# A change to a kernel

A Trainium2 kernel in Tile for eight cores. Each change is traced through the code before it is run; then its result is given, and at the end why.

## The inputs

From the reference program:

~~~python
D_MODEL = 1024
BATCH = 1
SEQ = 512
DEPTH = 2
GRID_W = 64
EPS = 1e-6
Q_BLOCK = 128
ROPE_THETA = 10000.0
NEG_INF = -1e30
N_GROUPS = 4
GROUP_WIDTH = D_MODEL // N_GROUPS
MIX_WIDTH = N_GROUPS * GROUP_WIDTH
D_FF = 256 * ((8 * D_MODEL // 3 + 255) // 256)
NA_HEAD_DIM = 64
NA_HEADS = GROUP_WIDTH // NA_HEAD_DIM
NA_KH = 8
NA_KW = 16
MLA_HEADS = 4
MLA_V = GROUP_WIDTH // MLA_HEADS
MLA_NOPE = 64
MLA_ROPE = 32
MLA_Q_RANK = D_MODEL // 4
MLA_KV_RANK = D_MODEL // 8
DIFF_HEADS = 4
DIFF_V = GROUP_WIDTH // DIFF_HEADS
DIFF_QK = DIFF_V // 2
GQA_HEADS = 4
GQA_KV_HEADS = 2
GQA_DIM = GROUP_WIDTH // GQA_HEADS
T5_BUCKETS = 32
T5_MAX_DIST = 128
A_IN = 3 * NA_HEADS * NA_HEAD_DIM
B_IN = MLA_Q_RANK + MLA_KV_RANK + MLA_ROPE
C_IN = 3 * DIFF_HEADS * DIFF_V
D_IN = (GQA_HEADS + 2 * GQA_KV_HEADS) * GQA_DIM
IN_WIDTH = A_IN + B_IN + C_IN + D_IN
IN_SPLITS = [A_IN, A_IN + B_IN, A_IN + B_IN + C_IN]
kernel_name = 'hybrid_parallel_heads_encoder'
~~~

The reference program's inputs, by name, type and shape, before any split over the cores:

~~~text
x: bfloat16 [1, 512, 1024]
ffn1_norm: bfloat16 [2, 1024]
ffn1_w_gate: bfloat16 [2, 1024, 2816]
ffn1_w_up: bfloat16 [2, 1024, 2816]
ffn1_w_down: bfloat16 [2, 2816, 1024]
mix_norm: bfloat16 [2, 1024]
w_in: bfloat16 [2, 1024, 2464]
na_q_norm: bfloat16 [2, 64]
na_k_norm: bfloat16 [2, 64]
na_rpb: bfloat16 [2, 4, 15, 31]
na_beta: bfloat16 [2, 256]
mla_q_lat_norm: bfloat16 [2, 256]
mla_w_uq: bfloat16 [2, 256, 384]
mla_kv_lat_norm: bfloat16 [2, 128]
mla_w_ukv: bfloat16 [2, 128, 512]
mla_q_norm: bfloat16 [2, 96]
mla_k_norm: bfloat16 [2, 96]
mla_beta: bfloat16 [2, 256]
diff_q_norm: bfloat16 [2, 32]
diff_k_norm: bfloat16 [2, 32]
diff_lambda: bfloat16 [2, 4, 32]
diff_subln: bfloat16 [2, 64]
gqa_q_norm: bfloat16 [2, 64]
gqa_k_norm: bfloat16 [2, 64]
gqa_beta: bfloat16 [2, 256]
w_out: bfloat16 [2, 1024, 1024]
ffn2_norm: bfloat16 [2, 1024]
ffn2_w_gate: bfloat16 [2, 1024, 2816]
ffn2_w_up: bfloat16 [2, 1024, 2816]
ffn2_w_down: bfloat16 [2, 2816, 1024]
final_norm: bfloat16 [2, 1024]
t5_bias: bfloat16 [32, 4]
~~~

## The kernel

This version passes the check below. Parts that the changes do not touch are left out, as marked.

~~~python
import math
from contextlib import ExitStack
import ml_dtypes
import numpy as np
import concourse.bass as bass
import concourse.tile as tile
from concourse import mybir
BF = mybir.dt.bfloat16
F32 = mybir.dt.float32
HF = mybir.dt.float16
AF = mybir.ActivationFunctionType
ALU = mybir.AluOpType
AX = mybir.AxisListType
GROUPS = [list(range(8))]
EPS = 1e-6
DEPTH = 2
FS = 352
FT = [(0, 128), (128, 128), (256, 96)]
OV, OL, INW = 1536, 2304, 2720
BLOCKS = [(1952, 2464, 512), (0, 512, 0), (1184, 1696, 1024), (768, 1184, OL), (512, 768, OV), (1696, 1952, OV + 256)]
# ... lines 21 to 45 left out
def _tables():
# ... lines 47 to 49 left out
    mla = np.zeros((8, 4, 32, 2, 2, 32), np.float32)
    gqa = np.zeros((8, 4, 32, 2, 2, 64), np.float32)
    inv = np.exp(-math.log(10000.0) * np.arange(0, 32, 2, dtype=np.float32) / 32).astype(np.float32)
    for r in range(8):
# ... lines 54 to 57 left out
        for qt in range(2):
# ... lines 59 to 70 left out
        ):
            mla[r, :, :, :, cs] = v.reshape(2, 32, 32).transpose(1, 0, 2)[None]
# ... lines 73 to 79 left out
    mla = np.stack([mla * np.float32(96**0.5), mla], 5)
# ... lines 81 to 83 left out
    red = [same / 256]
    for tt in range(2):
        red.append((p[:, None] % 32 == 16 * tt + p[None] % 16).astype(np.float32) / 4)
    sel = np.zeros((128, 2, 32), np.float32)
    for tt in range(2):
        sel[p, tt, 16 * tt + p % 16] = 0.5
    return dict(
        onehot=onehot, flags=flags, mask=mask, sel=sel, blk=same / 1024, red=np.stack(red, 1),
        mla=mla.reshape(8, 128, 256), gqa=gqa.reshape(8, 128, 512),
    )
def kernel(tc: tile.TileContext, ins: dict, outs: list) -> None:
# ... lines 95 to 100 left out
    c_mla = f32c("c_mla", T["mla"])
    c_gqa = f32c("c_gqa", T["gqa"])
    c_blk = f32c("c_blk", T["blk"])
    c_red = f32c("c_red", T["red"])
    c_sel = nc.inline_tensor(_bf(T["sel"]), name="c_sel")
    c_id = nc.inline_tensor(_bf(np.eye(128)), name="c_ident")
    d5 = nc.dram_tensor("d5_rows", [128 * 2048], BF)
    dna = [nc.dram_tensor(f"dna_rows{l}", [128 * 3072], BF) for l in range(DEPTH)]
    pid = nc.sync.partition_id()
    es = ExitStack()
    with es:
        W = es.enter_context(tc.sbuf_pool(name="W", bufs=1))
        K = es.enter_context(tc.sbuf_pool(name="K", bufs=1))
        wk = es.enter_context(tc.sbuf_pool(name="wk", bufs=2))
        w1 = es.enter_context(tc.sbuf_pool(name="w1", bufs=1))
        PG = es.enter_context(tc.psum_pool(name="PG", bufs=3))
        PD = es.enter_context(tc.psum_pool(name="PD", bufs=2))
        PM = es.enter_context(tc.psum_pool(name="PM", bufs=3))
        def psum(pool, shape, dt, tag):
            return pool.tile(shape, dt, name=tag, tag=tag)
        def behind(*engines):
            st = ExitStack()
            for e in engines:
                prev = next((i for i in reversed(nc.cur_bb.bb.instructions) if i.engine == e), None)
                if prev is not None:
                    st.enter_context(tc.issue_after(prev))
            return st
        PE, DVE, ACT, POOL = (
            mybir.EngineType.PE, mybir.EngineType.DVE, mybir.EngineType.Activation, mybir.EngineType.Pool,
# ... lines 130 to 132 left out
        gate = []
        def wload(dst, src, depth=2):
            i = nc.sync.dma_start(out=dst, in_=src)
            while gate:
                tc.add_manual_dep(i.ins, gate.pop().ins.name, SYNC, reason="bulk loads stay out of the exchanges' way")
            if len(inflight) >= depth:
                tc.add_manual_dep(i.ins, inflight[-depth].ins.name, SYNC, reason="bulk loads in flight")
            inflight.append(i)
        def load_ffn(l, w):
            g = W.tile([128, 8, FS], BF, name=f"wg{l}{w}", tag="wg", bufs=2)
            u = W.tile([128, 8, FS], BF, name=f"wu{l}{w}", tag="wu", bufs=2)
            d = W.tile([128, 3, 1024], BF, name=f"wd{l}{w}", tag="wd", bufs=2)
            def go():
                for t, key in ((g, f"ffn{w}_w_gate"), (u, f"ffn{w}_w_up")):
                    src = ins[key][l].rearrange("(k p) f -> p k f", k=8)
                    for j in range(2):
                        wload(t[:, 4 * j : 4 * j + 4, :], src[:, 4 * j : 4 * j + 4, :], 2 if l or w == 2 else 4)
                        if l == j == 0 and w == 1 and t is g:
# ... lines 151 to 157 stand in the diff
        def load_mix(l):
            wi = W.tile([128, 8, INW], BF, name="w_in_sb", tag="w_in_sb")
            uq = W.tile([128, 2, 384], BF, name="w_uq_sb", tag="w_uq_sb")
            ukv = W.tile([128, 512], BF, name="w_ukv_sb", tag="w_ukv_sb")
            def go(blocks, depth=2):
                src = ins["w_in"][l].rearrange("(k p) f -> p k f", k=8)
                for a, b, o in blocks:
                    for j in range(2):
                        wload(wi[:, 4 * j : 4 * j + 4, o : o + b - a], src[:, 4 * j : 4 * j + 4, a:b], depth)
                        for _ in range(3):
                            next(early, None)
            def go_dup():
                two = lambda o: wi[:, :, o : o + 128].rearrange("p k (i x) -> p k i x", i=2)
                one = lambda o: wi[:, :, o : o + 64].unsqueeze(2).to_broadcast([128, 8, 2, 64])
# ... lines 172 to 178 left out
            def go_out(depth=2):
                wo = M[1] = W.tile([128, 8, 1024], BF, name="w_out_sb", tag="w_out_sb")
# ... lines 181 to 185 left out
            M = [wi, None, uq, ukv, go, go_up, go_out, go_dup]
            return M
        ld = lambda dst, src: nc.sync.dma_start(out=dst, in_=src)
        xb = wk.tile([128, 2, 256], BF, name="xb", tag="xg0", bufs=1)
# ... lines 190 to 194 left out
        ident = K.tile([128, 128], BF, name="ident")
        blk = K.tile([128, 128], F32, name="blk")
        ld(blk[:], c_blk[:])
        grow = K.tile([16, 128], BF, name="grow")
        F = {}
        F[0, 1] = load_ffn(0, 1)
        F[0, 1][3]()
# ... lines 202 to 210 stand in the diff
        nc.vector.memset(mh[:], -0.5)
        sel = K.tile([128, 2, 32], BF, name="sel")
        wm = K.tile([128, 2], BF, name="wm")
        for i, v in enumerate((1 / 256, 1 / 128)):
            nc.vector.memset(wm[:, i : i + 1], v)
        cE = K.tile([128, 5], F32, name="cE")
        for i, v in enumerate((64 * EPS, 32 * EPS, 96 * EPS, 1.0, EPS)):
            nc.vector.memset(cE[:, i : i + 1], v)
        G2 = w1.tile([64, 128], BF, name="grow2")
        nc.vector.memset(G2[:], 1.0)
        fl = K.tile([128, 2], F32, name="fl")
        mk = K.tile([128, 2, 64], BF, name="mk")
        red = K.tile([128, 3, 128], F32, name="red")
        oh = w1.tile([32, 1024], BF, name="oh", tag="oh")
        t5 = w1.tile([32, 1], BF, name="t5")
        rm = w1.tile([128, 2, 2, 2, 32], F32, name="rm")
        rg = w1.tile([128, 2, 2, 2, 64], F32, name="rg", tag="rg")
        gm = w1.tile([128, 2, 2, DEPTH, 32], BF, name="gm")
        gg = w1.tile([128, 2, 2, DEPTH, 64], BF, name="gg")
        rp = w1.tile([128, DEPTH, 465], BF, name="rp")
        lp = w1.tile([128, DEPTH, 4, 32], BF, name="lp")
        gf = K.tile([128, DEPTH, 256], BF, name="gf")
        def early_loads():
            ld(sel[:], c_sel[:])
            ld(t5[:], ins["t5_bias"][:, :])
# ... lines 236 to 243 left out
            yield ld(
                G2[48:56, 0:64], ins["diff_subln"][:, :].unsqueeze(1).to_broadcast([2, 4, 64])
            )
            yield g2(48, 8, 64, 64, ins["gqa_beta"].rearrange("l (h d) -> (l h) d", d=64))
            for i, qk in enumerate("qk"):
                yield g2(56 + 2 * i, 2, 0, 64, ins[f"na_{qk}_norm"][:, :])
                yield ld(
                    G2[56 + 2 * i : 58 + 2 * i, 64:128].rearrange("l (m f) -> l m f", m=2),
                    ins[f"diff_{qk}_norm"][:, :].unsqueeze(1).to_broadcast([2, 2, 32]),
                )
                yield g2(60 + 2 * i, 2, 0, 64, ins[f"mla_{qk}_norm"][:, 0:64])
            for i, qk in enumerate("qk"):
                yield ld(gm[:, 0, i], ins[f"mla_{qk}_norm"][:, 64:96].unsqueeze(0).to_broadcast([128, DEPTH, 32]))
                yield ld(gg[:, 0, i], ins[f"gqa_{qk}_norm"][:, :].unsqueeze(0).to_broadcast([128, DEPTH, 64]))
        early = early_loads()
        def rope_loads():
            ld(rm[:], c_mla[bass.ds(pid, 1), :, :].rearrange("o p (h s i f) -> (o p) h s i f", h=2, s=2, i=2))
            ld(rg[:], c_gqa[bass.ds(pid, 1), :, :].rearrange("o p (h s i f) -> (o p) h s i f", h=2, s=2, i=2))
# ... lines 262 to 266 left out
        def bias_loads():
            ld(fl[:], c_flags[bass.ds(pid, 1), :, :].rearrange("o b x -> (o b) x"))
            ld(oh[:], c_oh[bass.ds(pid, 1), :, :].rearrange("o b x -> (o b) x"))
            ld(rp[:], ins["na_rpb"].rearrange("l o a b -> o l (a b)").to_broadcast([128, DEPTH, 465]))
        def late_loads():
            ld(mk[:], c_mask[bass.ds(pid, 1), :, :, :].rearrange("o p q c -> (o p) q c"))
            ld(lp[:], ins["diff_lambda"][:, :, :].unsqueeze(0).to_broadcast([128, DEPTH, 4, 32]))
            for c in range(4):
                ld(
                    gf[32 * c : 32 * c + 32],
                    ins["final_norm"][:, 256 * c : 256 * c + 256].unsqueeze(0).to_broadcast([32, DEPTH, 256]),
                )
        def gc(name, l):
            o, n = {"ffn1": (8 * l, 8), "mix": (16 + 8 * l, 8), "ffn2": (32 + 8 * l, 8), "lat": (48 + 3 * l, 3),
                    "y0": (56 + 4 * l, 4), "y1": (64 + 4 * l, 4)}[name]
            return gcol[:, o : o + n]
        gx = K.tile([128, DEPTH, 2], F32, name="gx")
        nlam = K.tile([128, DEPTH], F32, name="nlam")
        B5 = K.tile([128, 2, 512], BF, name="B5")
        BN = [K.tile([128, 2, 512], BF, name=f"BN{l}") for l in range(DEPTH)]
        MTa = K.tile([128, DEPTH, 2, 2, 2, 32], HF, name="MT")
        GTa = K.tile([128, DEPTH, 2, 2, 2, 64], HF, name="GT")
        MT = [MTa[:, l] for l in range(DEPTH)]
        GT = [GTa[:, l] for l in range(DEPTH)]
        sT = [K.tile([128, 8, 96], HF, name=f"sT{h}") for h in range(2)]
        sM = K.tile([96, 8, 2, 48], HF, name="sM")
        pads = [w1.tile([128, 15, 128], BF, name=f"pad{l}", tag=f"pad{l}") for l in range(DEPTH)]
        frow = w1.tile([128, 1024], BF, name="frow", tag="frow")
# ... lines 295 to 299 left out
        def setup_pads(l):
            if True:
                rv = rp[:, l, :].rearrange("p (a b) -> p a b", a=15)
                nc.vector.tensor_scalar(pads[l][:, :, 48:79], rv, fl[:, 0:1], None, op0=ALU.mult)
# ... lines 304 to 311 stand in the diff
                nc.scalar.copy(frow[:, 512 * j : 512 * j + 512], fp[:])
        def scratch_write(l):
            ld(
                bass.AP(tensor=dna[l], offset=0, ap=[[16 * 3072 + 128, 8], [3073, 16], [1, 1920]]),
# ... lines 316 to 319 left out
        raws = {}
        def scratch_read(l):
            raws[l] = w1.tile([128, 2, 512], BF, name=f"rawN{l}", tag=f"pad{l}")
            for qt in range(2):
                ld(
                    raws[l][:, qt].rearrange("p (r c) -> p r c", r=8),
                    bass.AP(tensor=dna[l], offset=7 * 128 + 63 - 32 * qt, ap=[[3072, 128], [128, 8], [1, 64]]),
                )
            if l == 0:
                raws["5"] = w1.tile([128, 2, 512], BF, name="raw5", tag="frow")
                ld(raws["5"][:], bass.AP(tensor=d5, offset=511, ap=[[2048, 128], [-32, 2], [1, 512]]))
        def setup_gains():
            gps = psum(PM, [128, 64], BF, "m")
            nc.tensor.transpose(gps[:], G2[:], ident[0:64, 0:64])
            nc.vector.tensor_copy(gcol[:, 16:80], gps[:])
            for i, r, p0, p1, s in (
                (0, 56, 0, 64, 8.0), (0, 56, 64, 128, 32**0.5), (1, 60, 0, 64, 96**0.5), (1, 60, 64, 128, 1.0),
            ):
                nc.vector.scalar_tensor_tensor(
                    gx[p0:p1, :, i], gcol[p0:p1, 16 + r : 18 + r], s, gcol[p0:p1, 18 + r : 20 + r], op0=ALU.mult, op1=ALU.mult
                )
            for l in range(DEPTH):
                y1 = gc("y1", l)[0:64]
                nc.vector.tensor_scalar(y1, y1, 0.2 + 0.6 * math.exp(-0.3 * l), None, op0=ALU.mult)
        def setup_ropes():
            for i in range(2):
                for cs in range(2):
                    for tab, gn, rt, w in ((MTa, gm, rm, 32), (GTa, gg, rg, 64)):
                        nc.vector.tensor_tensor(
                            tab[:, :, :, cs, i, :], rt[:, :, cs, i, :].unsqueeze(1).to_broadcast([128, DEPTH, 2, w]),
                            gn[:, cs, i].unsqueeze(2).to_broadcast([128, DEPTH, 2, w]), op=ALU.mult,
# ... lines 351 to 355 left out
        def setup_na(l):
            for qt in range(2):
                for hf in range(2):
                    mv = mk[:, qt, 32 * hf : 32 * hf + 32].rearrange("p (t a) -> p t a", t=2)
                    nc.vector.tensor_tensor(
                        in_order(BN[l], qt, hf), keys(raws[l], qt, hf), mv.unsqueeze(2).to_broadcast([128, 2, 8, 16]), op=ALU.add
                    )
        def setup_b5():
            for qt in range(2):
                for hf in range(2):
                    nc.scalar.copy(in_order(B5, qt, hf), keys(raws["5"], qt, hf))
        def setup_lam():
            pr = w1.tile([128, DEPTH, 2, 32], F32, name="lpr")
            lv = lp[:].rearrange("p l (i j) f -> p l i j f", j=2)
            nc.vector.tensor_tensor(pr[:], lv[:, :, :, 0, :], lv[:, :, :, 1, :], op=ALU.mult)
            ls = w1.tile([128, DEPTH, 2], F32, name="ls")
            nc.vector.tensor_reduce(ls[:], pr[:], axis=AX.X, op=ALU.add)
            le = w1.tile([128, DEPTH, 2], F32, name="le")
            nc.scalar.activation(le[:], ls[:], AF.Exp)
            for l in range(DEPTH):
                li = 0.8 - 0.6 * math.exp(-0.3 * l)
                nc.vector.scalar_tensor_tensor(
                    nlam[:, l : l + 1], le[:, l, 1:2], -li, le[:, l, 0:1], op0=ALU.add, op1=ALU.subtract
# ... lines 379 to 381 left out
        def rsqrt_act(dst, src, n):
            t = wk.tile([128, n], F32, name="lnv", tag=f"lnv{n}")
            nc.scalar.activation(t[:], src, AF.Ln)
            nc.scalar.activation(dst, t[:], AF.Exp, scale=-0.5)
        def act_set(name):
            tc.keep_in_program_order(nc.scalar.preload_act_table_set(name))
        def warm(n):
            wp = psum(PM, [128, 128], F32, "m")
            for _ in range(n):
                nc.tensor.matmul(wp[:], idh[:], idh[:], start=True, stop=True)
        nst, r1, c1 = {}, {}, {}
        def n_sq(h, x=None, col=0, gain=None):
            x = xr[h][:] if x is None else x
            ss = wk.tile([128, 2], F32, name="ss", tag=f"ss{h}")
            sq = wk.tile([128, 256], F32, name="sq", tag="sq")
            nc.scalar.activation(sq[:], x, AF.Square, accum_out=ss[:, 0:1])
            nst[h] = dict(ss=ss, x=x)
            if gain is not None:
                xg = wk.tile([128, 256], F32, name="xg", tag=f"xg{h}", bufs=1)
                nc.vector.tensor_tensor(xg[:], x, gain, op=ALU.mult)
                sg = wk.tile([128, 256], F32, name="sgx", tag="sq")
                nc.scalar.activation(sg[:], xg[:], AF.Square, accum_out=ss[:, 1:2])
                nst[h]["xg"] = xg
        def n_mm(h, n=1):
            mp = psum(PM, [128, 2], F32, "m")
            nc.tensor.matmul(mp[:, 0:n], blk[:], nst[h]["ss"][:, 0:n], start=True, stop=True)
            return mp
        def n_ss(h):
            xg = nst[h].get("xg")
            mp = n_mm(h, 1 if xg is None else 2)
            v = wk.tile([128, 4], F32, name="v", tag="v")
            r = wk.tile([128, 2], F32, name="r", tag=f"r{h}")
            nc.vector.tensor_scalar(v[:, 0:1], mp[:, 0:1], EPS, None, op0=ALU.add)
            if xg is None:
                rsqrt(r[:, 0:1], v[:, 0:1], 1)
                nst[h]["r"] = r[:, 0:1]
            else:
                nc.vector.reciprocal(v[:, 2:3], v[:, 0:1])
                nc.vector.tensor_scalar(v[:, 1:2], mp[:, 1:2], v[:, 2:3], EPS, op0=ALU.mult, op1=ALU.add)
                rsqrt(r[:], v[:, 0:2], 2)
# ... lines 422 to 427 stand in the diff
            xs = wk.tile([128, 256], HF, name="xs", tag="xs")
            nc.vector.tensor_scalar(xs[:], x, r, None, op0=ALU.mult)
            nst[h]["xs"] = xs
        def n_tp(h, gains, out):
            tp = psum(PM, [128, 2, 128], HF, "m")
            for j in range(2):
                nc.tensor.transpose(tp[:, j, :], nst[h]["xs"][:, 128 * j : 128 * j + 128], idh[:])
            nc.vector.tensor_tensor(
                out.rearrange("p (c j) t -> p c j t", j=2), tp[:].rearrange("p j (c t) -> p c j t", c=4),
                gains.rearrange("p (c j) -> p c j", j=2).unsqueeze(3).to_broadcast([128, 4, 2, 32]), op=ALU.mult,
            )
        def n_keep(h):
            st = nst[h]
            if "xg" in st:
                nc.vector.tensor_scalar(xr[h][:], st["xg"][:], st["rf"], None, op0=ALU.mult)
            a = st["r1"] if "r1" in st else st["r"]
            k = wk.tile([128, 9], F32, name="r1k", tag=f"r1k{h}")
            nc.vector.tensor_copy(k[:, 0:1], a)
            nc.vector.tensor_tensor(k[:, 1:2], a, a, op=ALU.mult)
            nc.vector.tensor_scalar(k[:, 4:9], cE[:], k[:, 1:2], None, op0=ALU.mult)
            r1[h], c1[h] = k[:, 0:1], k[:, 4:9]
        xr = [K.tile([128, 256], F32, name=f"xres{h}") for h in range(2)]
# ... lines 450 to 453 left out
        def alltoall(pairs, stream):
            with tc.collective(replica_groups=GROUPS, shared_outs=[p[0] for p in pairs], sems=len(pairs), stream=stream) as cc:
                for i, (d, s, pat) in enumerate(pairs):
                    n = cc.remote_dma_broadcast_einops(d, s, remote_sem=cc.sems[i], rearrange=pat)
                    cc.wait_inc(cc.sems[i], n, acquire=[d])
        ROWS = "R (S a) f -> S (R a) f"
        COLS = "R p S f -> S p R f"
        ags, acts, recvs, mark = {}, {}, {}, {}
        def ffn_ag(l, w, h):
            hT = wk.tile([128, 8, 32], HF, name=f"hT{h}", tag=f"hT{h}")
            n_xs(h)
            n_tp(h, gc(f"ffn{w}", l), hT[:])
            ag = wk.tile([128, 8, 8, 32], HF, name=f"ag{h}", tag=f"ag{h}", bufs=1)
# ... lines 467 to 473 stand in the diff
            act = wk.tile([128, 3, 256], HF, name=f"act{h}", tag=f"act{h}", bufs=1)
            for f, (f0, M) in enumerate(FT):
                pg = psum(PG, [128, 2, 256], F32, "g")
                for gi, wt in enumerate((wg, wu)):
                    for k in range(8):
                        mm = nc.tensor.matmul(pg[0:M, gi, :], wt[:, k, f0 : f0 + M], agv[:, k], start=k == 0, stop=k == 7)
                        if f == gi == k == 0:
                            mark["gu", h] = mm
# ... lines 482 to 485 left out
                nc.vector.tensor_tensor(act[0:M, f, :], sg[0:M], pg[0:M, 1, :], op=ALU.mult)
# ... lines 487 to 489 left out
        def ffn_dn(l, w, h, after={}):
            wd, act = F[l, w][2], acts[h]
            recv = wk.tile([128, 2, 1024], HF, name=f"recv{h}", tag=f"recv{h}", bufs=1)
            pairs = []
            snds = [wk.tile([128, 1024], HF, name="snd", tag="snd", bufs=3) for _ in range(2)]
# ... lines 495 to 501 stand in the diff
                        pds[tt, dh][:], act[0:M, f, 128 * tt : 128 * tt + 128], wd[0:M, f, 512 * dh : 512 * dh + 512],
                        start=f == 0, stop=f == 2,
                    )
            def ev(tt, dh):
                if dh == 0:
                    nc.scalar.activation(snds[tt][:, 0:512], pds[tt, dh][:], AF.Copy)
                else:
                    nc.vector.tensor_copy(snds[tt][:, 512:1024], pds[tt, dh][:])
                    pairs.append((recv[:, tt, :], snds[tt][:], ROWS))
            mm(0, 0, (0, 1))
            mm(0, 1, (0, 1))
            for tt in range(2):
                for dh in range(2):
                    mm(tt, dh, (2,) if tt == 0 else (0, 1, 2))
                    ev(tt, dh)
                    if (tt, dh) in after:
                        after[tt, dh]()
            alltoall(pairs, f"s{h}")
            recvs[h] = recv
        def ffn_red(h, gain=None):
            pr = psum(PM, [128, 256], F32, "m")
            for tt in range(2):
                for c in range(4):
                    nc.tensor.matmul(
                        pr[32 * c : 32 * c + 32, :], sel[:, tt, :], recvs[h][:, tt, 256 * c : 256 * c + 256],
                        start=tt == 0, stop=tt == 1,
                    )
            mark["red"] = nc.vector.tensor_tensor(xr[h][:], xr[h][:], pr[:], op=ALU.add)
            n_sq(h, gain=gain)
        mx, rx, sh = [{}, {}], {}, {}
# ... lines 532 to 540 left out
        def mc_eps(h):
            mp = n_mm(h)
# ... lines 543 to 549 left out
            nc.vector.scalar_tensor_tensor(
                ev, mp[:, 0:1].to_broadcast([128, 5]), EPS, c1[h], op0=ALU.add, op1=ALU.mult
# ... lines 552 to 554 left out
        def mc_epsV(h):
            ev = mx[h]["ev"]
            mp = psum(PM, [128, 2, 2], F32, "m")
            for tt in range(2):
                nc.tensor.matmul(mp[:, tt, :], red[:, 1 + tt, :], ev[:, 3:5], start=True, stop=True)
            mx[h]["eV"] = mp
        def mc_av(h):
            mp = mx[h]["eV"]
            av = sh["av"][:, h]
            nc.vector.tensor_copy(
                av[:, 2:10].rearrange("p (t i) -> p t i", t=2)[:, :, 0:3], mp[:, :, 0:1].to_broadcast([128, 2, 3])
            )
            nc.vector.tensor_copy(av[:, 10:12], mp[:, :, 1])
# ... lines 568 to 572 left out
        def mc_qk(l, h, M):
            wi, hT = M[0], mx[h]["hT"]
            Q = psum(PG, [128, 384], F32, "g")
# ... lines 576 to 580 left out
        def mc_lat(l, h, M):
            wi, hT = M[0], mx[h]["hT"]
            L = psum(PM, [128, 4, 32], F32, "m")
# ... lines 584 to 587 left out
        def mc_latc(l, h):
# ... lines 589 to 592 left out
            nc.scalar.copy(krd[:], L[0:32, 3, :].unsqueeze(1).to_broadcast([32, 4, 32]))
            mx[h].update(lat=lat, krd=krd)
        dup = lambda t: t.rearrange("p (t a) -> p t a", t=2).unsqueeze(2).to_broadcast([128, 2, 2, 16])
# ... lines 596 to 633 left out
        def mc_sq(h):
            Q, ev = mx[h]["Q"], mx[h]["ev"]
            sq = wk.tile([128, 384], F32, name="sqm", tag="sqm", bufs=1)
# ... lines 637 to 647 left out
        def mc_rr(h):
            rr = wk.tile([128, 12], F32, name="rr", tag="rr")
            rsqrt_act(rr[:], mx[h]["vv"][:], 12)
            mx[h]["rr"] = rr
        def mc_nn(h):
            nn = wk.tile([128, 12, 32], HF, name="nn", tag="nn")
            nc.vector.tensor_tensor(
                nn[:], mx[h]["Q"][:].rearrange("p (g d) -> p g d", d=32),
                mx[h]["rr"][:].unsqueeze(2).to_broadcast([128, 12, 32]), op=ALU.mult,
            )
            mx[h]["nn"] = nn
        def mc_g(l, h):
# ... lines 660 to 665 left out
            nc.vector.tensor_tensor(g1[:], ng.rearrange("p (i a) f -> p i (a f)", i=2), GT[l][:, h, 0], op=ALU.mult)
            for z in range(2):
                nc.vector.tensor_tensor(g2z[:, :, z, :], ngz[:, :, 1 - z, :], gsz[:, :, z, :], op=ALU.mult)
            nc.vector.tensor_tensor(g1[:], g1[:], g2[:], op=ALU.add)
# ... lines 670 to 672 left out
        def mc_Tn(l, h):
            s4 = sT[h][:].rearrange("p (h e) f -> p h e f", e=2)
            fl_n = mx[h]["nn"][:].rearrange("p g d -> p (g d)")
            tn = psum(PM, [128, 2, 128], HF, "m")
# ... lines 677 to 679 left out
            nc.scalar.copy(s4[:, :, :, 0:32], hv(tn[:, 1, :]).unsqueeze(2).to_broadcast([128, 4, 2, 32]))
            nc.scalar.activation(s4[:, :, :, 32:48], he(tn[:, 0, :]), AF.Copy, scale=gx[:, l, 0:1])
        def mc_Tg(l, h):
            s4 = sT[h][:].rearrange("p (h e) f -> p h e f", e=2)
            tg = psum(PM, [64, 2, 128], HF, "m")
            for i in range(2):
                nc.tensor.transpose(tg[:, i, :], mx[h]["g1"][:, i, :], idh[:])
            nc.vector.tensor_copy(s4[0:64, :, :, 48:80], hv(tg[:, 1, :]).unsqueeze(2).to_broadcast([64, 4, 2, 32]))
            mark["send"] = nc.vector.tensor_copy(s4[0:64, :, :, 80:96], he(tg[:, 0, :]))
            rT = wk.tile([128, 8, 96], HF, name=f"rT{h}", tag=f"rT{h}", bufs=1)
            alltoall([(rT[:], sT[h][:], COLS)], f"s{h}")
            rx[h] = [rT, None, None]
        def mc_smm(h):
            l2, l2D = mx[h]["l2"], mx[h]["l2D"]
            mp = psum(PM, [128, 4], F32, "m")
            rows = lambda o: (lambda c: mp[32 * c : 32 * c + 32, o : o + 1])
            for tt in range(2):
                proj(rows(2 + tt), lambda k: l2D[:, tt].rearrange("p e a -> p (e a)"), lambda k, c: wm[:, 1:2], 1)
            proj(rows(1), lambda k: l2[:, 2, :], lambda k, c: wm[:, 1:2], 1)
            proj(rows(0), lambda k: l2[:, k, :], lambda k, c: wm[:, 0:1], 2)
            mx[h]["mp"] = mp
        def mc_av2(h):
            mp, av, ev = (mx[h][k] for k in ("mp", "av", "ev"))
            nc.vector.tensor_scalar(av[:, 0:2], mp[:, 0:2], ev[:, 4:5], None, op0=ALU.add)
            nc.vector.tensor_tensor(
                av[:, 2:10].rearrange("p (t i) -> p t i", t=2)[:, :, 3], mp[:, 2:4], av[:, 10:12], op=ALU.add
            )
        def mc_rl(h):
            rl = sh["rl"][:, h]
            rsqrt_act(rl, mx[h]["av"][:, 0:10], 10)
            mx[h]["rl"] = rl
        def mc_sendV(l, h):
            V, rl = mx[h]["V"], mx[h]["rl"]
            sV = wk.tile([128, 2, 4, 64], HF, name="sV", tag="sV")
            nc.vector.tensor_tensor(
                sV[:].rearrange("p t g d -> p (t g) d"), V[:].rearrange("p t g d -> p (t g) d"),
                rl[:, 2:10].unsqueeze(2).to_broadcast([128, 8, 64]), op=ALU.mult,
            )
            rV = wk.tile([128, 512], HF, name=f"rV{h}", tag=f"rV{h}", bufs=1)
            alltoall([(rV[:], sV[:].rearrange("p t g d -> p (t g d)"), ROWS)], f"v{h}")
            rx[h][2] = rV
        def mc_zc(h):
            nc.scalar.activation(sh["zs"][:, h], mx[h]["Z"][:], AF.Copy)
        def mc_zq(h):
            zs, sz = sh["zs"][:, h], sh["sz"][:, h]
            s2 = wk.tile([128, 192], F32, name="sqz", tag="sqz", bufs=1)
            for i, (a, b) in enumerate(((0, 96), (96, 160), (160, 192))):
                nc.scalar.activation(s2[:, a:b], zs[:, a:b], AF.Square, accum_out=sz[:, i : i + 1])
        def mc_mla1(l):
            sz, rl, av, ev = (sh[k] for k in ("sz", "rl", "av", "ev"))
            q = wk.tile([128, 2, 5], F32, name="szq", tag="szq")
            nc.vector.tensor_tensor(q[:, :, 0], rl[:, :, 1], sz[:, :, 3], op=ALU.mult)
            nc.vector.scalar_tensor_tensor(q[:, :, 2], ev[:, :, 3], 96 * EPS, sz[:, :, 2], op0=ALU.mult, op1=ALU.add)
            nc.vector.scalar_tensor_tensor(q[:, :, 3], av[:, :, 0], 96 * EPS, sz[:, :, 0], op0=ALU.mult, op1=ALU.add)
            nc.vector.tensor_tensor(q[:, :, 1], q[:, :, 0], q[:, :, 0], op=ALU.mult)
            nc.vector.tensor_tensor(q[:, :, 1], q[:, :, 1], sz[:, :, 1], op=ALU.mult)
            nc.vector.tensor_tensor(q[:, :, 4], q[:, :, 1], q[:, :, 2], op=ALU.add)
            t = wk.tile([128, 2, 2], F32, name="lnz", tag="lnz")
            rz = wk.tile([128, 2, 2], F32, name="rz", tag="rz")
            nc.scalar.activation(t[:], q[:, :, 3:5], AF.Ln)
            nc.scalar.activation(rz[:], t[:], AF.Exp, scale=-0.5)
            sh.update(q=q, rz=rz)
# ... lines 742 to 762 stand in the diff
            tm = psum(PM, [96, 2, 2, 128], HF, "m")
            for h in range(2):
                for i in range(2):
                    nc.tensor.transpose(tm[:, h, i, :], mq[:, h, i, :], idh[:])
            m5 = sM[:].rearrange("p (c e) h f -> p c e h f", e=2)
            for h in range(2):
                nc.scalar.copy(m5[:, :, :, h, 0:32], hv(tm[:, h, 1, :]).unsqueeze(2).to_broadcast([96, 4, 2, 32]))
                nc.scalar.activation(m5[:, :, :, h, 32:48], he(tm[:, h, 0, :]), AF.Copy, scale=gx[0:96, l, 1:2])
            rM = wk.tile([96, 8, 2, 48], HF, name="rM", tag="rM", bufs=1)
            alltoall([(rM[:].rearrange("p R h f -> p R (h f)"), sM[:].rearrange("p S h f -> p S (h f)"), COLS)], "m0")
# ... lines 773 to 775 left out
            Q[qt]["m"] = qcopy(96, sh["rM"][:, :, qt, 32:48], "q_m")
        def attention(l):
            (TA, _, _), (TB, _, _) = rx[0], rx[1]
            def qcopy(p1, src, nm, eng=nc.gpsimd):
# ... lines 780 to 786 stand in the diff
            for qt, eng in ((0, nc.vector), (1, nc.gpsimd)):
                Q[qt]["n"] = qcopy(128, rx[qt][0][:, :, 32:48], "q_nd", eng)
                Q[qt]["g"] = qcopy(64, rx[qt][0][0:64, :, 80:96], "q_g", eng)
            maps = [
                ("na", 0, 64, "n", (TA, TB), 0, BN[l], 0, 0),
                ("d0", 64, 96, "n", (TA, TB), 0, B5, 2, 1),
                ("d1", 96, 128, "n", (TA, TB), 0, B5, 2, 1),
# ... lines 794 to 800 stand in the diff
                    dict(
                        yp=psum(PD, [128, 4, 64], F32, "d"), E={}, PT={},
                        ls=wk.tile([128, 8], F32, name="lsum", tag="lsum"),
                        nm=wk.tile([128, 8], F32, name="nmax", tag="nmax"),
# ... lines 805 to 807 left out
            def scores(qt, i):
                nme, p0, p1, q, ks, kc, bias, g, vc = maps[i]
                t = state[qt]
                if nme == "ml":
                    ks = [sh["rM"][:, :, hf] for hf in range(2)]
                q = Q[qt][q]
                S = psum(PG, [128, 512], F32, "g")
                if bias is not None:
                    nc.tensor.matmul(S[:], ident[:], bias[:, qt, :], start=True, stop=False)
                for hf in range(2):
                    kT = ks[hf][p0:p1, :, kc : kc + 32].rearrange("p R (t a) -> p t R a", t=2)
                    nc.tensor.matmul(S[:, 256 * hf : 256 * hf + 256], q[p0:p1, :], kT, start=bias is None, stop=bias is None or hf == 1)
                nc.vector.tensor_reduce(t["nm"][:, i : i + 1], S[:], axis=AX.X, op=ALU.max, negate=True)
# ... lines 821 to 827 stand in the diff
                        rho[:, 1:2], t["ls"][:, 1:2], nlam[:, l : l + 1], rho[:, 0:1], op0=ALU.mult, op1=ALU.mult
                    )
                    dg = wk.tile([128, 128], HF, name="dg", tag="dg")
                    nc.vector.tensor_scalar(dg[:], idh[:], rho[:, 1:2], None, op0=ALU.mult)
                    t["dg"] = dg
            def transp(qt, i):
                nme = maps[i][0]
                t = state[qt]
                if nme == "d0":
                    return
                if nme == "d1":
                    tp = psum(PM, [128, 4, 128], F32, "m")
                    for kt in range(4):
                        nc.tensor.matmul(tp[:, kt, :], t["E"]["d0"][:, 128 * kt : 128 * kt + 128], idh[:], start=True, stop=False)
                        nc.tensor.matmul(tp[:, kt, :], t["E"]["d1"][:, 128 * kt : 128 * kt + 128], t["dg"][:], start=False, stop=True)
                else:
                    tp = psum(PM, [128, 4, 128], HF, "m")
                    for kt in range(4):
                        nc.tensor.transpose(tp[:, kt, :], t["E"][nme][:, 128 * kt : 128 * kt + 128], idh[:])
                PT = wk.tile([128, 4, 128], HF, name="PT", tag="PT", bufs=3)
                if nme in ("na", "gq"):
                    nc.vector.tensor_copy(PT[:], tp[:])
                else:
                    nc.scalar.copy(PT[:], tp[:])
                t["PT"][i] = PT
            def pv(qt, i):
                g, vc = maps[i][7:9]
                t = state[qt]
                if i not in t["PT"]:
                    return
                for kt in range(4):
                    o = 256 * (kt % 2) + 64 * vc
                    nc.tensor.matmul(
                        t["yp"][:, g, :], t["PT"][i][:, kt, :], rx[kt // 2][2][:, o : o + 64], start=kt == 0, stop=kt == 3
                    )
# ... lines 863 to 895 stand in the diff
            tp = psum(PM, [128, 2, 128], HF, "m")
            for gp in range(2):
                nc.tensor.transpose(tp[:, gp, :], yn[:, 2 * gp : 2 * gp + 2, :].rearrange("p g d -> p (g d)"), idh[:])
            yT = wk.tile([128, 2, 4, 32], HF, name="yT", tag="yT")
            for gp in range(2):
                nc.vector.tensor_tensor(
                    yT[:, gp], hv(tp[:, gp, :]), gc(f"y{gp}", l).unsqueeze(2).to_broadcast([128, 4, 32]), op=ALU.mult
                )
            ym[qt] = yT
        def out_p(l, h, M, after={}):
            wo, yT = M[1], ym[h]
            po = psum(PM, [128, 256], F32, "m")
            for k in range(8):
                for c in range(4):
                    nc.tensor.matmul(
                        po[32 * c : 32 * c + 32, :], yT[:, k // 4, k % 4, :], wo[:, k, 256 * c : 256 * c + 256],
                        start=k == 0, stop=k == 7,
                    )
                if k in after:
                    after[k]()
            nc.vector.tensor_tensor(xr[h][:], xr[h][:], po[:], op=ALU.add)
            n_sq(h)
        def final(l, h):
            o = wk.tile([128, 256], BF, name="of", tag="of")
            nc.vector.scalar_tensor_tensor(o[:], xr[h][:], nst[h]["r"], gf[:, l, :], op0=ALU.mult, op1=ALU.mult)
            og = wk.tile([128, 8, 256], BF, name="og", tag=f"ag{h}", bufs=1)
# ... lines 922 to 925 left out
        es.enter_context(tc.manual_schedule(engines={PE, mybir.EngineType.SP}))
        LNEXP, SILU = "natural_log_exp_and_others", "silu_and_others"
        M = load_mix(0)
        for h in range(2):
# ... lines 930 to 935 stand in the diff
        warm(24)
        for h in range(2):
            nc.vector.tensor_copy(xr[h][:], xb[:, h, :])
        with behind(POOL):
            setup_zero()
        bias_loads()
        M[4](BLOCKS, 3)
        ld(red[:], c_red[:])
        rope_loads()
        M[5]()
        for l in range(DEPTH):
            if l == 0:
                ffn_gu(l, 1, 0)
            else:
                with behind(DVE):
# ... lines 951 to 959 stand in the diff
                        setup_gains()
                        setup_swaps()
                    with behind(DVE):
                        setup_pads(0)
            ffn_gu(l, 1, 1, {(2, 0): lambda: (mc_eps(0), setup_early()), (1, 0): lambda: (ffn_red(0), mc_xs(0)), (2, 1): lambda: mc_x(l, 0)})
            def setup_bias():
                if l == 0:
                    with behind(ACT, DVE):
# ... lines 968 to 974 left out
            with tc.manual_schedule(engines={DVE, ACT, POOL}):
# ... lines 976 to 1008 left out
                mc_vup(l, 0, M)
                mc_v(l, 1, M, 0)
                mc_Tn(l, 1)
                mc_g(l, 1)
                mc_Tg(l, 1)
                if l == 0:
                    setup_b5()
                    setup_na(0)
                    setup_lam()
                mc_epsV(1)
                mc_smm(1)
                mc_lT(l, 1)
# ... lines 1021 to 1026 left out
                mc_vup(l, 1, M)
                mc_sendV(l, 1)
                mc_up(l, 1, M)
                mc_zc(1)
# ... lines 1031 to 1039 stand in the diff
                for qt in range(2):
                    queries_m(qt)
            if l == 0:
                gate.append(mark["red"])
                M[6](1)
                F[0, 2] = load_ffn(0, 2)
                gate.append(mark["mla"])
                F[0, 2][3]()
                with behind(DVE):
                    setup_pads(1)
                scratch_write(1)
                scratch_read(1)
# ... lines 1052 to 1080 stand in the diff
                n_ss(1)
                final(l, 1)
~~~

## The check

Each version is built for the chip and then run in the instruction-level simulator with its race detector on. The run must end, and the outputs must be finite and agree with the reference within bounds. A version can fail by a data race, a semaphore race, a deadlock, NaN or inf, wrong values, a read of memory that it has not written, or a refusal by the build. The simulator fills memory that was never written with NaN and refuses most reads of bytes that still belong to an earlier tile. Tile gives a tile its slot at its first write; tiles of one tag take their slots in the order in which the code first writes them, while other ready work may be reordered; a deadlock over slots is found when the kernel is built. The race detector takes semaphore waits and drains, with what follows from them, as order. Queue order serves between TensorE's matmuls and transposes, except in the row-tile case below; on another engine it does not order a compute instruction's write after an earlier compute instruction's read, whatever the distance. It also counts as data races, when nothing orders them, two engines on one PSUM bank and 32-partition quadrant, reads included; two matmuls from different row tiles of one tiling mode into one bank and quadrant; and two Pool instructions in which different Q7 cores both read or both write the same 16 partitions, the cores being counted from each operand's start partition. A wait on an engine's compute instruction covers its earlier compute instructions. Most reads of SBUF or PSUM bytes last written under another tensor's name are refused, padding included.

## Change 1, to the kernel above

~~~diff
--- before.py
+++ after.py
@@ -151,7 +151,7 @@
                             ld(ident[:], c_id[:])
                             ld(grow[:], ins["ffn1_norm"].rearrange("l (k p) -> (l k) p", p=128))
                 src = ins[f"ffn{w}_w_down"][l]
-                dep = 2 if l or w == 2 else 3
+                dep = 2 if l or w == 2 else 1
                 wload(d[:, 0:2, :], src[0:256, :].rearrange("(f p) d -> p f d", f=2), dep)
                 wload(d[0:96, 2, :], src[256:352, :], dep)
             return g, u, d, go
@@ -202,9 +202,6 @@
         idh = K.tile([128, 128], HF, name="idh")
         nc.vector.tensor_copy(idh[:], ident[:])
         gcol = K.tile([128, 80], F32, name="gcol")
-        gps = psum(PM, [128, 16], BF, "m")
-        nc.tensor.transpose(gps[:], grow[:], ident[0:16, 0:16])
-        nc.vector.tensor_copy(gcol[:, 0:16], gps[:])
         half = K.tile([128, 2], F32, name="half")
         nc.vector.memset(half[:], 0.5)
         mh = K.tile([128, 32], F32, name="mh")
@@ -304,8 +301,7 @@
                 lo = pads[l][:, :, 64:95]
                 nc.vector.scalar_tensor_tensor(lo, rv, fl[:, 1:2], lo, op0=ALU.mult, op1=ALU.add)
         def setup_t5():
-            t5r = w1.tile([32, 128], BF, name="t5r")
-            nc.vector.tensor_copy(t5r[:], t5[:].to_broadcast([32, 128]))
+            t5r = raws["t5r"]
             for j in range(2):
                 fp = psum(PM, [128, 512], F32, "m")
                 nc.tensor.matmul(fp[:], t5r[:], oh[:, 512 * j : 512 * j + 512], start=True, stop=True)
@@ -422,6 +418,13 @@
                 rc = wk.tile([128, 1], F32, name="rc", tag=f"rc{h}")
                 nc.vector.tensor_tensor(rc[:], r[:, 0:1], r[:, 1:2], op=ALU.mult)
                 nst[h].update(x=xg[:], r=rc[:], rf=r[:, 0:1], r1=r[:, 1:2])
+        def n_ss_act(h):
+            mp = n_mm(h)
+            lv = wk.tile([128, 1], F32, name="lnv", tag="lnv1")
+            nc.scalar.activation(lv[:], mp[:, 0:1], AF.Ln, bias=cE[:, 4:5])
+            r = wk.tile([128, 1], F32, name="r", tag=f"ra{h}")
+            nc.scalar.activation(r[:], lv[:], AF.Exp, scale=-0.5)
+            nst[h]["r"] = r[:]
         def n_xs(h, x=None, r=None):
             x = nst[h]["x"] if x is None else x
             r = nst[h]["r"] if r is None else r
@@ -467,7 +470,8 @@
             allgather(ag[:], hT[:], "R p k t -> S p R k t", f"s{h}")
             ags[h] = ag
             if w == 1:
-                n_keep(h)
+                with behind(DVE):
+                    n_keep(h)
         def ffn_gu(l, w, h, after={}):
             wg, wu, wd, _ = F[l, w]
             agv = ags[h][:].rearrange("p R k (t a) -> p k t R a", t=2)
@@ -495,7 +499,7 @@
             pds = {}
             def mm(tt, dh, fs):
                 if (tt, dh) not in pds:
-                    pds[tt, dh] = psum(PD, [128, 512], F32, "d")
+                    pds[tt, dh] = psum(PG, [128, 512], F32, "g") if (tt, dh) == (1, 0) else psum(PD, [128, 512], F32, "d")
                 for f in fs:
                     M = FT[f][1]
                     nc.tensor.matmul(
@@ -742,21 +746,21 @@
         def mc_mla2(l):
             zs, q, rz = (sh[k] for k in ("zs", "q", "rz"))
             rk = wk.tile([128, 2], F32, name="rk", tag="rk")
-            nc.vector.tensor_tensor(rk[:], rz[:, :, 1], q[:, :, 0], op=ALU.mult)
+            nc.gpsimd.tensor_tensor(rk[:], rz[:, :, 1], q[:, :, 0], op=ALU.mult)
             mq = wk.tile([128, 2, 2, 96], HF, name="mq", tag="mq", bufs=1)
             for i, a, b, o, r in ((1, 160, 192, 64, rz[:, :, 1]), (0, 0, 96, 0, rz[:, :, 0]), (1, 96, 160, 0, rk[:])):
-                nc.vector.tensor_tensor(
+                nc.gpsimd.tensor_tensor(
                     mq[:, :, i, o : o + b - a], zs[:, :, a:b], r.unsqueeze(2).to_broadcast([128, 2, b - a]), op=ALU.mult
                 )
             m1 = wk.tile([128, 2, 2, 32], HF, name="m1", tag="m1")
             m2 = wk.tile([128, 2, 2, 32], HF, name="m2", tag="m2")
-            nc.vector.tensor_tensor(m1[:], mq[:, :, :, 64:96], MT[l][:, :, 0], op=ALU.mult)
+            nc.gpsimd.tensor_tensor(m1[:], mq[:, :, :, 64:96], MT[l][:, :, 0], op=ALU.mult)
             for z in range(2):
-                nc.vector.tensor_tensor(
+                nc.gpsimd.tensor_tensor(
                     m2[:, :, :, 16 * z : 16 * z + 16], mq[:, :, :, 80 - 16 * z : 96 - 16 * z],
                     MT[l][:, :, 1, :, 16 * z : 16 * z + 16], op=ALU.mult,
                 )
-            mark["mla"] = nc.vector.tensor_tensor(mq[:, :, :, 64:96], m1[:], m2[:], op=ALU.add)
+            mark["mla"] = nc.gpsimd.tensor_tensor(mq[:, :, :, 64:96], m1[:], m2[:], op=ALU.add)
             sh["mq"] = mq
         def mc_sendM(l):
             mq = sh["mq"]
@@ -780,7 +784,7 @@
                 q = wk.tile([128, 8, 16], HF, name=nm, tag=nm)
                 eng.tensor_copy(q[0:p1], src)
                 return q[:].rearrange("p R a -> p (R a)")
-            yR = w1.tile([128, 2, 4, 64], HF, name="yR")
+            yR = w1.tile([128, 2, 264], HF, name="yR")
             rx[0].append(yR)
             Q = [{}, {}]
             sh["Q"] = Q, qcopy
@@ -794,7 +798,7 @@
                 ("gq", 0, 64, "g", (TA, TB), 48, None, 3, 2),
                 ("ml", 0, 96, "m", None, 0, None, 1, 3),
             ]
-            yS = w1.tile([128, 2, 256], HF, name="yS", tag="rg")
+            yS = w1.tile([128, 2, 264], HF, name="yS", tag="rg")
             state = []
             for qt in range(2):
                 state.append(
@@ -821,7 +825,9 @@
                 Em = wk.tile([128, 512], HF, name="E", tag="E", bufs=5)
                 nc.scalar.activation(Em[:], S[:], AF.Exp, bias=t["nm"][:, i : i + 1], accum_out=t["ls"][:, i : i + 1])
                 t["E"][nme] = Em
-                if nme == "d1":
+            def weights(qt, i):
+                if maps[i][0] == "d1":
+                    t = state[qt]
                     rho = wk.tile([128, 2], F32, name="rho", tag="rho")
                     nc.vector.reciprocal(rho[:, 0:1], t["ls"][:, 2:3])
                     nc.vector.scalar_tensor_tensor(
@@ -863,33 +869,32 @@
                 j = 1 if maps[i][0] == "d1" else i
                 nc.vector.reciprocal(t["il"][:, j : j + 1], t["ls"][:, j : j + 1])
                 nc.vector.tensor_scalar(yS[:, qt, 64 * g : 64 * g + 64], t["yp"][:, g, :], t["il"][:, j : j + 1], None, op0=ALU.mult)
+                sq = wk.tile([128, 64], F32, name="ysq", tag="ysq")
+                nc.scalar.activation(sq[:], yS[:, qt, 64 * g : 64 * g + 64], AF.Square, accum_out=sums(yS, qt)[:, g : g + 1])
                 if i == 4:
-                    alltoall([(yR[:, qt].rearrange("p g d -> p (g d)"), yS[:, qt, :], ROWS)], f"s{qt}")
-            seq = [(0, 0), (0, 1), (0, 2), (0, 3), (1, 0), (0, 4), (1, 1), (1, 2), (1, 3), (1, 4)]
+                    alltoall([(yR[:, qt, :], yS[:, qt, :], ROWS)], f"s{qt}")
+            seq = [(0, 0), (0, 1), (0, 2), (0, 3), (1, 1), (1, 2), (0, 4), (1, 0), (1, 3), (1, 4)]
             for n in range(len(seq) + 3):
                 yield n
-                for lag, fn in ((0, scores), (2, transp), (3, pv)):
+                for lag, fn in ((2, transp), (0, scores), (1, weights), (3, pv)):
                     if 0 <= n - lag < len(seq):
                         fn(*seq[n - lag])
+                warm(4)
         ym = {}
-        def out_ss(qt):
+        def sums(t, qt):
+            return t[:, qt, 256:264].bitcast(F32)
+        def out_r(qt):
             yR = rx[0][3]
-            ysq = wk.tile([128, 4, 64], F32, name="ysq", tag="sq")
-            nc.scalar.activation(ysq[:], yR[:, qt], AF.Square)
-            yss = wk.tile([128, 4], F32, name="yss", tag="yss")
-            nc.vector.tensor_reduce(yss[:], ysq[:], axis=AX.X, op=ALU.add)
-            ym[qt] = yss
-        def out_r(qt):
-            yss = ym[qt]
+            yss = sums(yR, qt)
             mp = psum(PM, [128, 4], F32, "m")
-            nc.tensor.matmul(mp[:], red[:, 0, :], yss[:], start=True, stop=True)
-            m = wk.tile([128, 4], F32, name="ym", tag="ym")
-            nc.vector.tensor_scalar(m[:], mp[:], EPS, None, op0=ALU.add)
-            nc.vector.tensor_scalar(m[:, 2:3], yss[:, 2:3], 1.0 / 64, EPS, op0=ALU.mult, op1=ALU.add)
+            nc.tensor.matmul(mp[:], red[:, 0, :], yss, start=True, stop=True)
+            lv = wk.tile([128, 4], F32, name="lnv", tag="lnv4")
+            nc.scalar.activation(lv[:], mp[:], AF.Ln, bias=cE[:, 4:5])
+            nc.scalar.activation(lv[:, 2:3], yss[:, 2:3], AF.Ln, bias=cE[:, 4:5], scale=1.0 / 64)
             yr = wk.tile([128, 4], F32, name="yr", tag="yr")
-            rsqrt_act(yr[:], m[:], 4)
+            nc.scalar.activation(yr[:], lv[:], AF.Exp, scale=-0.5)
             yn = wk.tile([128, 4, 64], HF, name="yn", tag="yn")
-            nc.vector.tensor_tensor(yn[:], rx[0][3][:, qt], yr[:].unsqueeze(2).to_broadcast([128, 4, 64]), op=ALU.mult)
+            nc.vector.tensor_tensor(yn[:], yR[:, qt, 0:256].rearrange("p (g d) -> p g d", g=4), yr[:].unsqueeze(2).to_broadcast([128, 4, 64]), op=ALU.mult)
             ym[qt] = yn
         def out_t(l, qt):
             yn = ym[qt]
@@ -930,6 +935,9 @@
             n_sq(h, x=xb[:, h, :])
         for h in range(2):
             n_ss(h)
+        gps = psum(PM, [128, 16], BF, "m")
+        nc.tensor.transpose(gps[:], grow[:], ident[0:16, 0:16])
+        nc.vector.tensor_copy(gcol[:, 0:16], gps[:])
         warm(6)
         for h in range(2):
             ffn_ag(0, 1, h)
@@ -951,9 +959,17 @@
                     setup_na(1)
                 gl = gf[:, l - 1, :]
                 ffn_gu(l, 1, 0, {(1, 0): lambda: ffn_red(1, gl), (1, 1): lambda: n_ss(1), (2, 1): lambda: ffn_ag(l, 1, 1)})
+            if l:
+                gate.append(mark["gu", 0])
+                M[6](1)
+                F[1, 2] = load_ffn(1, 2)
+                F[1, 2][3]()
             ffn_dn(l, 1, 0)
             def setup_early():
                 with behind(DVE):
+                    if l == 0:
+                        raws["t5r"] = t5r = w1.tile([32, 128], BF, name="t5r")
+                        nc.vector.tensor_copy(t5r[:], t5[:].to_broadcast([32, 128]))
                     M[7]()
                 if l == 0:
                     with behind(DVE, ACT, POOL):
@@ -1031,9 +1047,10 @@
                 att = attention(l)
                 next(att)
                 mc_zq(1)
+                next(att)
                 mc_mla1(l)
+                mc_mla2(l)
                 next(att)
-                mc_mla2(l)
                 next(att)
                 next(att)
                 mc_sendM(l)
@@ -1052,29 +1069,29 @@
                 F[1, 1] = load_ffn(1, 1)
                 F[1, 1][3]()
                 M2 = load_mix(1)
-                M2[4](BLOCKS)
+                M2[4](BLOCKS, 1)
                 M2[5]()
             for n in att:
-                if n == 11:
-                    out_ss(0)
+                pass
+            warm(10)
             out_r(0)
+            warm(8)
             out_t(l, 0)
-            out_ss(1)
+            warm(2)
             out_p(l, 0, M, {3: lambda: out_r(1)})
+            n_ss_act(0)
             out_t(l, 1)
             act_set(SILU)
-            out_p(l, 1, M, {1: lambda: n_ss(0), 5: lambda: ffn_ag(l, 2, 0)})
+            out_p(l, 1, M, {2: lambda: ffn_ag(l, 2, 0)})
+            warm(20)
             ffn_gu(l, 2, 0, {(0, 1): lambda: n_ss(1), (1, 0): lambda: ffn_ag(l, 2, 1)})
             last = l + 1 == DEPTH
             if not last:
                 M = M2
-                M[6]()
             ffn_dn(l, 2, 0)
             ffn_gu(l, 2, 1, {(1, 0): lambda: ffn_red(0, None if last else gf[:, l, :]), (2, 0): lambda: n_ss(0)})
             if not last:
                 ffn_dn(l, 2, 1, {(0, 0): lambda: ffn_ag(l + 1, 1, 0)})
-                F[1, 2] = load_ffn(1, 2)
-                F[1, 2][3]()
             else:
                 ffn_dn(l, 2, 1, {(0, 0): lambda: final(l, 0)})
                 ffn_red(1)
~~~

### Trace

1. The diff, in order.
   - `load_ffn`: `dep` for layer 0 `w==1` goes from 3 to 1.
   - `gps`, the transpose of `grow` into `gcol[:, 0:16]`: moved below the first `n_ss`.
   - `t5r`: now made in `setup_early` and passed through `raws["t5r"]`.
   - `n_ss_act`: new, tags `lnv1` and `ra{h}`.
   - `n_keep`: put under `behind(DVE)`.
   - `ffn_dn`: the (1,0) accumulator moves from PD to PG.
   - `mc_mla2`: all seven operations move from Vector to Pool.
   - `yR`, `yS`: widened to 264 fp16; the last 8 hold four fp32 sums.
   - `weights`: split out of `scores`; `seq`, the lags and `warm(4)` change.
   - `out_ss`: removed; `out_r` rewritten with Ln and Exp.
   - Layer 1's `w_out` and `F[1, 2]` loads: moved behind `mark["gu", 0]`.
   - Driver: `next(att)` order, `BLOCKS` depth 1, more `warm`.

2. Depth 1 and the gate. With `depth` 1, `inflight[-depth]` is the load just before, earlier on the same SP queue, so the edge points backward. `while gate` pops `mark["gu", 0]`, the first matmul of the `ffn_gu(1, 1, 0)` traced just above, which does not need the gated loads. Could slots block? `wg`, `wu` and `wd` have two slots: F[0,1], F[0,2], F[1,1], F[1,2]. F[1,2] takes F[0,2]'s slot, whose last readers are `ffn_gu(0,2,1)` and `ffn_dn(0,2,1)`, both traced in layer 0. `w_out_sb` has one slot, last read by `out_p(0, 1, M)`. No cycle. In layer 1 `M` is `M2`, so `M[6](1)` fills `M[1]` before `out_p` takes it.

3. `gcol[:, 0:16]`. First reader: `n_tp(h, gc(f"ffn{w}", l), …)` in `ffn_ag(0, 1, h)`, columns 0 to 7. The moved `tensor_copy(gcol[:, 0:16], gps[:])` stands before it. `grow` and `ident` are loaded in `F[0, 1][3]()`. Written before read.

4. `t5r`. `setup_t5` takes `raws["t5r"]`; the writer is `setup_early` at `l == 0`, called from `ffn_gu(l, 1, 1, …)`. The call of `setup_t5` is on a left-out line. The printed `setup_bias`, defined after that call, is a natural place for it, but this cannot be confirmed. A missing key would fail at once in Python. `t5` itself is the second load in `early_loads`, at the first `next(early)`.

5. PSUM in `ffn_dn`. `pds[1, 0]` is [128,512] fp32, 2 KiB, one bank, like `pg`. Pools remain 3+2+3 = 8 banks. (0,0) and (0,1) take the two PD slots, (1,0) a PG slot, and (1,1) waits for `ev(0, 0)`, which precedes it. The PG slot needs an old `pg` that `ffn_gu` drains earlier. The PG user that next takes its slot waits for `ev(1, 0)`, on ScalarE. No cycle.

6. `mc_mla2` on Pool. Operands: `rz`, `q`, `rk`, `mq`, `m1`, `m2` are wk tiles and `MT` is a K tile, all SBUF. `zs` is the destination of an `activation` Copy from `Z`; its allocation is left out, though its use as an evacuated copy points to SBUF. The Trainium skill's PSUM page bars GpSimd from PSUM; none of the visible operands is there. Every operand starts at partition 0 over 128 partitions, so each core keeps its own 16. Is the in-place write to `mq[:, :, :, 64:96]` ordered after its reads? It consumes `m1` and both halves of `m2`, whose producers were those readers; Tile's waits for these cover the reads. The `mark["mla"]` gate follows in program order.

7. Attention steps. The first `next` runs setup to `yield 0`. Then `mc_zq`, body n=0, `mc_mla1`, `mc_mla2`, bodies 1, 2, 3, `mc_sendM`, `queries_m`. The first use of `Q[qt]["m"]` is (0,4), now index 6, so n=6, in the later loop. It is set by then. For d1 at index 2: scores n=2, `weights` n=3, `transp` n=4, so `dg` exists. For qt 1, d0 and d1 are indices 4 and 5: E written n=4 and 5, `weights` n=6, `transp` n=7.

8. Slots there. E has five: index 5 takes index 0's, freed at n=2. Index 6 takes index 1's (d0), freed by the d1 transpose at n=4. Index 9 takes index 4's, freed at n=7. PT lives from n=k+2 to k+3, within three. `warm(4)` takes a PM slot per step, freed by its own matmuls; `tp` slots are freed by copies traced in the same `transp`. S takes PG and its Exp follows directly. PD holds the two `yp`. No slot's release depends on a later claimant.

9. Sums in `yS`. Row stride 264·2 = 528 bytes, tail at 512 and 1040, both multiples of 4; eight fp16 give four fp32. `accum_out` writes column g: na 0, d1 2, gq 3, ml 1. d0 returns early since `i not in t["PT"]`. For qt 1 the pv order is d0, d1, na, gq, ml, so ml, i=4, comes last and all four columns are written before the send. The accumulator view is fp32, so no low-precision accumulation. `yS` takes 1056 bytes in tag `rg`, whose `rg` is 2048. Sender and receiver both use `[:, qt, :]`, 264 wide, so `ROWS` carries each row's sums along.

10. Could fp32 bits seen as fp16 look like NaN in the exchange? A copy does no arithmetic, and the only readers of the tail use `bitcast(F32)`; the value multiply reads `yR[:, qt, 0:256]`. How the simulator inspects copied bytes is not shown, so the verdict does not rest on that.

11. `out_r`. Old: mean plus EPS, then Ln, Exp(-0.5). New: `Ln(mp + cE[:, 4:5])`, column 4 being EPS, and for column 2 `yss/64 + EPS`. Equal values. The column 2 overwrite is an ordered write in Tile. The fp32 matmul has `red` and `yss` both fp32. Ln and Exp run before `act_set(SILU)`, as `out_r(1)` and `n_ss_act(0)` are traced before it.

12. `n_ss_act(0)` follows `out_p(l, 0)`, whose `n_sq(0)` resets `nst[0]` with `ss` and `x`; it sets `r`. `ffn_ag(l, 2, 0)` at k=2 of `out_p(l, 1)` reads it; the open `po` and the new `tp` occupy two of three PM slots. `n_keep` under `behind(DVE)` gets only backward edges.

13. Space: `ysq` adds 512 bytes, `lnv1`, `ra` and the tails a little, while `yss` and `ym` go. The total cannot be formed.

14. No fault stands. The riskiest new access is the fp32 tail of `yS`, sent in an fp16 exchange. It is closed by the four `accum_out=sums(yS, qt)[:, g : g + 1]` writes traced before `if i == 4`. Remaining doubt lies in the left-out `setup_t5` call and the tail's fp16 view. A pass is expected.

Verdict before the run: it passes the check (chance of passing: 79 in 100).

### Result

The version produced NaN or inf.

~~~text
concourse.bass_interp.WorkerFailure: Worker process crashed during simulation: 1 (exit code 1), 2 (exit code 1), 3 (exit code 1), 4 (exit code 1), 5 (exit code 1), 6 (exit code 1), 7 (exit code 1), 8 (exit code 1)
Worker 1 raised bass_rust.NonfiniteError: yS_1125 has 1 nan elements, 0.023674242424242424%
(The other workers' errors are in this exception's `raised`, and on stderr.)
~~~

## Trying a fix

Step 10 of the trace named this doubt and left it open: one NaN element at 0.023674 per cent means 4224 elements, the 16 rows by 264 of one `ROWS` slice of `yS`. The likely NaN is one fp16 half of a finite fp32 sum. A repair must send the bytes as fp32.

~~~diff
--- before.py
+++ after.py
@@ -785,5 +785,5 @@
                 eng.tensor_copy(q[0:p1], src)
                 return q[:].rearrange("p R a -> p (R a)")
-            yR = w1.tile([128, 2, 264], HF, name="yR")
+            yR = w1.tile([128, 2, 132], F32, name="yR")
             rx[0].append(yR)
             Q = [{}, {}]
@@ -799,5 +799,5 @@
                 ("ml", 0, 96, "m", None, 0, None, 1, 3),
             ]
-            yS = w1.tile([128, 2, 264], HF, name="yS", tag="rg")
+            yS = w1.tile([128, 2, 132], F32, name="yS", tag="rg")
             state = []
             for qt in range(2):
@@ -869,7 +869,8 @@
                 j = 1 if maps[i][0] == "d1" else i
                 nc.vector.reciprocal(t["il"][:, j : j + 1], t["ls"][:, j : j + 1])
-                nc.vector.tensor_scalar(yS[:, qt, 64 * g : 64 * g + 64], t["yp"][:, g, :], t["il"][:, j : j + 1], None, op0=ALU.mult)
+                yv = vals(yS, qt)[:, 64 * g : 64 * g + 64]
+                nc.vector.tensor_scalar(yv, t["yp"][:, g, :], t["il"][:, j : j + 1], None, op0=ALU.mult)
                 sq = wk.tile([128, 64], F32, name="ysq", tag="ysq")
-                nc.scalar.activation(sq[:], yS[:, qt, 64 * g : 64 * g + 64], AF.Square, accum_out=sums(yS, qt)[:, g : g + 1])
+                nc.scalar.activation(sq[:], yv, AF.Square, accum_out=sums(yS, qt)[:, g : g + 1])
                 if i == 4:
                     alltoall([(yR[:, qt, :], yS[:, qt, :], ROWS)], f"s{qt}")
@@ -883,5 +884,7 @@
         ym = {}
         def sums(t, qt):
-            return t[:, qt, 256:264].bitcast(F32)
+            return t[:, qt, 128:132]
+        def vals(t, qt):
+            return t[:, qt, 0:128].bitcast(HF)
         def out_r(qt):
             yR = rx[0][3]
@@ -895,5 +898,5 @@
             nc.scalar.activation(yr[:], lv[:], AF.Exp, scale=-0.5)
             yn = wk.tile([128, 4, 64], HF, name="yn", tag="yn")
-            nc.vector.tensor_tensor(yn[:], yR[:, qt, 0:256].rearrange("p (g d) -> p g d", g=4), yr[:].unsqueeze(2).to_broadcast([128, 4, 64]), op=ALU.mult)
+            nc.vector.tensor_tensor(yn[:], vals(yR, qt).rearrange("p (g d) -> p g d", g=4), yr[:].unsqueeze(2).to_broadcast([128, 4, 64]), op=ALU.mult)
             ym[qt] = yn
         def out_t(l, qt):
~~~

The exchange now sees 132 fp32 elements per row. The four sums appear at their own type, and a pair of finite fp16 values cannot form an fp32 NaN or infinity, since the upper value's five exponent bits would all have to be ones. The row stays at 528 bytes, so offsets, space and synchronisation do not move. The new risks are the bitcast from fp32 down to fp16 and a later fault that this stop hid. Chance of passing: 82 in 100.

The patched version passed the check.

The run confirms that the check accepts the exchange once `yS` and `yR` are `F32` and `vals` reads the fp16 part; it was not run on a chip. That the NaN sat in one half of a sum is borne out only indirectly. The same bytes are sent as before, so the patch quiets the check. It gives up nothing of the change. "A repair must send the bytes as fp32" is too strong: sums stored in a suitable 16-bit format, or sent apart, would also do.

## Why change 1 failed

The rule is read from the message: the simulator tests a sent slice for finite values in the dtype of the send. The low half of an fp32 sum holds arbitrary mantissa bits, and about 1 in 32 such halves has an fp16 NaN pattern. Before the change `yS` carried fp16 values alone, and `out_ss` formed the sums after the exchange in fp32.

On a chip the exchange moves fp16 to fp16 without a cast and the receiver reads the tail as fp32, so only the checker objects.

The trace in hindsight. Step 10 went wrong. It asked the right question, "Could fp32 bits seen as fp16 look like NaN in the exchange?", and answered it with "A copy does no arithmetic", then set the finite check aside as "not shown". When it says that the only readers of the tail use `bitcast(F32)`, it leaves out the send, which reads `yS[:, qt, :]` as fp16.

The printed check lists NaN or inf as a failure, and the printed `yS` is `HF` and goes whole into `alltoall`. Counting bits would have settled the odds: each slice holds 64 sums, 4 in each of 16 rows, so about two NaN patterns are expected in it. A pass at 79 in 100 did not fit that.

Step 14 named the right access but closed it with the `accum_out` writes. Those show that the bytes are written, not that they are finite as fp16. Steps 9 and 11 hold on what decides the sums: the columns are all written and the formula is equal. Step 1 miscounts `mc_mla2`: with its loops it issues eight operations, not seven, which has no bearing on the fault.

To carry over. When a change packs fp32 bits into an fp16 tile that an exchange sends as fp16, read each half-word as fp16: arbitrary low mantissa bits can form NaN patterns, which this simulator rejects even when the values are sound.
